# A change to a kernel

A Trainium2 kernel in raw Bass. Each change is traced through the code before it is run; then its result is given, and at the end why.

## The inputs

From the reference program:

~~~python
D_MODEL = 1024
BATCH = 1
SEQ = 512
DEPTH = 2
GRID_W = 64
CTX_LEN = 256
N_MIXERS = 3
DN_ALPHA = (2 * DEPTH) ** 0.25
DN_BETA = (8 * DEPTH) ** -0.25
LN_EPS = 1e-5
RK_HEAD = 64
RK_HEADS = D_MODEL // RK_HEAD
RK_DECAY_LORA = 64
RK_ICLR_LORA = 64
RK_GATE_LORA = 128
RK_DECAY_SCALE = math.exp(-0.5)
RK_GN_EPS = 64e-5
POOL_WINDOWS = (2, 4, 8, 16)
POOL_GROUP = D_MODEL // len(POOL_WINDOWS)
GDN_HEAD = 128
GDN_HEADS = D_MODEL // GDN_HEAD
GDN_CONV = 4
GDN_CHUNK = 64
GDN_NORM_EPS = 1e-6
GDN_IN = 4 * D_MODEL + 4 * GDN_HEADS
D_FF = 2816
N_EXPERTS = 8
TOP_K = 2
D_FF_EXPERT = 1408
N_RWKV_LAYERS = len(range(0, DEPTH, N_MIXERS))
N_POOL_LAYERS = len(range(1, DEPTH, N_MIXERS))
N_GDN_LAYERS = len(range(2, DEPTH, N_MIXERS))
N_DENSE_LAYERS = len(range(0, DEPTH, 2))
N_MOE_LAYERS = len(range(1, DEPTH, 2))
DEPTH_2 = 1
GLA_HEADS = 4
GLA_VAL_WIDTH = D_MODEL // 2
GLA_DV = GLA_VAL_WIDTH // GLA_HEADS
GLA_DK = GLA_DV // 2
GLA_KEY_WIDTH = GLA_HEADS * GLA_DK
def setup_inputs(seed=0):
    out = dict(first_inputs(seed))
    for name, value in second_inputs(seed + 1).items():
        if name != "x":
            out[name + "_2"] = value
    return out
def setup_inputs(seed=0):
    import zlib
    import numpy as np
    out = dict(_drawn_inputs(seed))
    spreads = {}
    factors = {'ctx': 2.813,
     'c_ctx': 2.87,
     'rk_lnx_b': 4.004,
     'moe_router_b': 3.148,
     'gla_norm_w_2': 9.849,
     'router_group_b_2': 12.626,
     'router_expert_b_2': 13.763,
     'final_norm_w_2': 8.029,
     'rk_k_k': 3.644,
     'norm2_w_2': 3.794}
    for name, (base, spread) in spreads.items():
        noise = np.random.default_rng([zlib.crc32(name.encode()), seed]).standard_normal(out[name].shape)
        drawn = base * np.exp(spread * noise) if base else spread * noise
        out[name] = jnp.asarray(drawn.astype(out[name].dtype))
    for name, factor in factors.items():
        out[name] = (out[name] * factor).astype(out[name].dtype)
    return out
~~~

## The kernel

This version passes the check below. Parts that the changes do not touch are left out, as marked.

~~~python
import itertools
import math
from contextlib import ExitStack
import numpy as np
import concourse.bass as bass
from concourse import mybir
F32 = mybir.dt.float32
I32 = mybir.dt.int32
U32 = mybir.dt.uint32
ALU = mybir.AluOpType
ACT = mybir.ActivationFunctionType
AX = mybir.AxisListType
P = 128
D = 1024
KC = D // P
SEQ = 512
# ... lines 17 to 25 left out
RK_HEAD = 64
# ... lines 27 to 116 left out
def build(nc, t, out):
    with ExitStack() as top:
# ... lines 119 to 121 left out
        def sb(name, shape, dt=F32, stack=top):
            return stack.enter_context(nc.sbuf_tensor(name, shape, dt))
        k.sb = sb
        sem = lambda name: Signal(top.enter_context(nc.semaphore(name)))
        dma_sem = lambda name: Signal(top.enter_context(nc.semaphore(name)), 0)
        k.ps = top.enter_context(nc.psum_tensor("ps", [P, 8, 512], F32))
        k.prod_a, k.prod_v, k.free_a, k.free_v = sem("prod_a"), sem("prod_v"), sem("free_a"), sem("free_v")
        k.a_for_t, k.v_for_t, k.a_for_v, k.v_for_a = sem("a_for_t"), sem("v_for_t"), sem("a_for_v"), sem("v_for_a")
# ... lines 130 to 143 left out
        k.square_sums, k.rooted, k.scaled = dma_sem("square_sums"), dma_sem("rooted"), dma_sem("scaled")
# ... lines 145 to 151 left out
        k.eps = sb("eps", [P, 4])
# ... lines 153 to 164 left out
        with ExitStack() as s:
            rest = RestOfModulation(k, s)
            with ExitStack() as s1:
# ... lines 168 to 170 left out
                stage_rwkv_features(k, h, wb, rest)
            stage_key_directions(k, rest)
# ... lines 173 to 188 left out
def stage_modulation(k, h, next_wb):
    wide = 2 * D
    groups = wide // 512
    with ExitStack() as s:
# ... lines 193 to 196 left out
        rows = k.sb("mod_rows", [P, 512], stack=s)
# ... lines 198 to 202 left out
        with k.nc.Block() as block:
# ... lines 204 to 214 left out
                    sp.sem_inc(signal.sem, Signal.HEAD)
                sp.wait_ge(k.loaded[0].sem, k.loaded[0].at(16))
            @block.scalar
            def _(act):
                act.wait_ge(vec_landed, 16)
                for z, name in enumerate(("c", "c_ctx")):
                    act.activation(th[:, z, :], k.v(name), ACT.Tanh, scale=0.5)
                act.drain().then_inc(cond_tanh, 1)
                act.wait_ge(sums_ps, 1)
                for g in range(2, 4):
                    act.activation(rows[32 * g:32 * g + 2, :], k.ps[32 * g:32 * g + 2, 0, :], ACT.Copy)
                act.drain().then_inc(rows_ready, 1)
            @block.vector
            def _(dve):
                for n, eps in enumerate((RK_GN_EPS, LN_EPS, RMS_EPS, 1.0)):
                    dve.memset(k.eps[:, n:n + 1], eps)
                for w in k.router_w.values():
                    dve.memset(w[:, :, :], 0.0)
                dve.memset(rows[:, :], 0.0)
                dve.wait_ge(cond_tanh, 1)
                for z, name in enumerate(("c", "c_ctx")):
                    dve.scalar_tensor_tensor(c2[:, :, z], th[:, z, :], 1.0, k.v(name), ALU.add, ALU.mult)
                dve.drain()
                dve.tensor_scalar(c2[:, :, :], c2[:, :, :], 0.5, None, ALU.mult)
                dve.drain().then_inc(cond_ready, 1)
                dve.wait_ge(sums_ps, 1)
                for g in range(2):
                    dve.tensor_copy(rows[32 * g:32 * g + 2, :], k.ps[32 * g:32 * g + 2, 0, :])
                dve.drain().then_inc(rows_ready, 1)
                dve.wait_ge(mod_turned, 1)
                dve.tensor_tensor(
                    k.mod[:, 0, 0:2 * KC, :].rearrange("p (g o) z -> p g o z", o=4),
                    k.ps[:, 1, 0:32].rearrange("p (o g z) -> p g o z", g=4, z=2),
                    k.v("ada_b0")[:, 0:2 * KC].rearrange("p (g o) -> p g o", o=4)
                    .unsqueeze(3).to_broadcast([P, 4, 4, 2]), ALU.add)
                dve.drain()
                m = k.mod[:, 0, KC:2 * KC, :]
                dve.tensor_scalar(m, m, 1.0, None, ALU.add)
            @block.tensor
            def _(pe):
                picked = k.square("ident").rearrange("p (g r) -> p g r", g=4)[:, :, 0:2]
                pe.wait_ge(cond_ready, 1)
                for c in range(KC):
                    pe.wait_ge(ada_landed[c], 16)
                    for g in range(groups):
                        mm = pe.matmul(k.ps[32 * g:32 * g + 2, 0, :], c2[:, c, :], wb[:, c, g * 512:(g + 1) * 512],
                                       start=c == 0, stop=c == KC - 1)
                mm.then_inc(sums_ps, 1)
                pe.wait_ge(sq_landed, 16)
                pe.wait_ge(rows_ready, 2)
                for o in range(4):
                    mm = pe.matmul(k.ps[:, 1, o * 8:(o + 1) * 8], rows[:, o * P:(o + 1) * P], picked, start=True, stop=True)
                mm.then_inc(mod_turned, 1)
    k.loaded[0].base += 16
class RestOfModulation:
    BLOCK = 512
    RING = 3
    def __init__(self, k, stack):
        self.k, self.wide, self.skipped = k, 4 * D, 2 * D
        self.part_sum = k.sb("ada_rest_sum", [P, self.wide], stack=stack)
        self.landed = k.rest_landed
        self.used, self.summed, self.turned = (own_signal(k, stack, f"rest_{n}") for n in ("used", "summed", "turned"))
        self.pieces = KC * self.wide // self.BLOCK
    def columns(self, n):
        at = n // KC * self.BLOCK
        return slice(at, at + self.BLOCK)
    def load(self, pool, ring, n):
        rows, at = n % KC * P, self.skipped + self.columns(n).start
        if n >= self.RING:
            pool.wait_ge(self.used, n + 1 - self.RING)
        pool.dma_start(ring[:, n % self.RING, :], self.k.t["ada_w"][0, rows:rows + P, at:at + self.BLOCK]).then_inc(
            self.landed[n % self.RING], 16)
    def add(self, dve, ring, n):
        c, dst = n % KC, self.part_sum[:, self.columns(n)]
        dve.wait_ge(self.landed[n % self.RING], 16 * (n // self.RING + 1))
        if c == 0:
            ins = dve.tensor_scalar(dst, ring[:, n % self.RING, :], self.k.c2[:, c, 0:1], None, ALU.mult)
        else:
            ins = dve.scalar_tensor_tensor(dst, ring[:, n % self.RING, :], self.k.c2[:, c, 0:1], dst, ALU.mult, ALU.add)
        ins.then_inc(self.used, 1)
# ... lines 295 to 311 stand in the diff
        dve.tensor_scalar(m, m, 1.0, None, ALU.add)
def stage_rwkv_features(k, h, wb2, rest):
    nc, t = k.nc, k.t
    half = TOK // 2
    with ExitStack() as s:
        xx = k.sb("xx", [P, KC, TOK], stack=s)
        mix = k.sb("mix", [P, 2, KC, TOK], stack=s)
        zero = k.sb("zero", [P, CTX], stack=s)
        slots = [wb2[:, 0, :, :], wb2[:, 1, :, :], k.x[:, :, :]]
        wl = k.sb("wl", [P, 2, KC, P], stack=s)
        vst = k.sb("rkv_out", [P, 4, D], stack=s)
        slot_stored = [own_signal(k, s, f"slot_stored{j}") for j in range(4)]
        st = vst[:, :, 0:TOK]
        RH, WH, KH, VH, AH, GH = range(6)
        order = [RH, KH, VH, WH, AH, GH]
        weight_of = {RH: 0, KH: 1, VH: 2}
        groups = {RH: KC, KH: KC, VH: TOK // P, WH: 1, AH: 1, GH: 1}
        first = {}
        for m in order:
            first[m] = sum(groups[q] for q in order[:order.index(m)])
        total = sum(groups.values())
        hid = {WH: 0, AH: 1, GH: 2}
        chunk_mixed = own_signal(k, s, "chunk_mixed")
        ring = k.sb("ada_rest", [P, rest.RING, rest.BLOCK], stack=s)
        added_after = {1: (0, 16), 2: (16, 40), 3: (40, rest.pieces)}
        with nc.Block() as block:
            @block.gpsimd
            def _(pool):
                for n in range(rest.pieces):
                    rest.load(pool, ring, n)
            @block.sync
            def _(sp):
                for n, m in list(enumerate((RH, RH, KH, KH, VH, VH)))[2:]:
                    if n >= 3:
                        used = first[RH if n < 5 else KH] + (8 if n == 4 else 4)
                        sp.wait_ge(k.prod_a.sem, k.prod_a.at(used))
                    src = t["rk_w_rkv"][0, weight_of[m]].rearrange("(c p) n -> p c n", p=P)
                    sp.dma_start(slots[n % 3], src[:, :, n % 2 * 512:(n % 2 + 1) * 512]).then_inc(k.landed[n % 3].sem, 16)
                for n, (m, name) in enumerate(((WH, "rk_w1"), (AH, "rk_a1"), (GH, "rk_g1"))):
                    slot = n % 2
                    if n == 2:
                        sp.wait_ge(k.prod_a.sem, k.prod_a.at(first[AH]))
                    if m == GH:
                        sp.dma_start(wl[:, slot, :, :], t[name][0].rearrange("(c p) n -> p c n", p=P)).then_inc(
                            k.landed[3 + n].sem, 16)
                    else:
                        for z in range(2):
                            sp.dma_start(wl[:, slot, :, z * RK_LORA:(z + 1) * RK_LORA],
                                         t[name][0, z].rearrange("(c p) n -> p c n", p=P)).then_inc(
                                k.landed[3 + n].sem, 16)
                load_routers(k, sp)
            @block.vector
            def _(dve):
                dve.memset(zero[:, :], 0.0)
                dve.drain().then_inc(k.v_for_a.sem, 1)
                def minus(dst, shifted, own):
                    if shifted is None:
                        dve.tensor_scalar(dst, own, -1.0, None, ALU.mult)
                    else:
                        dve.tensor_tensor(dst, shifted, own, ALU.subtract)
                def modulate(c, z):
                    own = slice(CTX, TOK) if z == 0 else slice(0, CTX)
                    dve.tensor_scalar(h[:, c, own], h[:, c, own], k.mod[:, 0, KC + c, z:z + 1], k.mod[:, 0, c, z:z + 1],
                                      ALU.mult, ALU.add)
                def differences(c):
                    grid = lambda m: m[:, c, CTX:TOK].rearrange("p (r w) -> p r w", w=GRID_W)
                    d, g = grid(xx), grid(h)
                    W, R = GRID_W, ROWS
                    if c < KC // 4:
                        minus(d[:, :, 1:W], g[:, :, 0:W - 1], g[:, :, 1:W])
                        minus(d[:, :, 0:1], None, g[:, :, 0:1])
                    elif c < KC // 2:
                        minus(d[:, :, 0:W - 1], g[:, :, 1:W], g[:, :, 0:W - 1])
                        minus(d[:, :, W - 1:W], None, g[:, :, W - 1:W])
                    elif c < 3 * KC // 4:
                        minus(d[:, 1:R, :], g[:, 0:R - 1, :], g[:, 1:R, :])
                        minus(d[:, 0:1, :], None, g[:, 0:1, :])
                    else:
                        minus(d[:, 0:R - 1, :], g[:, 1:R, :], g[:, 0:R - 1, :])
                        minus(d[:, R - 1:R, :], None, g[:, R - 1:R, :])
# ... lines 392 to 414 left out
                for n in range(1, len(order)):
# ... lines 416 to 420 left out
                    for piece in range(*added_after.get(n, (0, 0))):
                        rest.add(dve, ring, piece)
            @block.tensor
            def _(pe):
# ... lines 425 to 431 left out
                                pe.wait_ge(k.free_a.sem, k.free_a.at(g + 1))
                            mm = pe.matmul(k.ps[:, 2 * g, :], slots[half_of_r][:, c, g * P:(g + 1) * P],
                                           mix[:, 0, c, CTX:TOK], start=c == 0, stop=c == KC - 1)
                            if c == KC - 1:
                                mm.then_inc(k.prod_a.sem, 1)
                for n, m in enumerate(order[1:], 1):
                    pe.wait_ge(k.v_for_t.sem, k.v_for_t.at(n))
                    x = mix[:, n % 2, :, :]
                    if m in weight_of:
                        halves = [2 * weight_of[m], 2 * weight_of[m] + 1]
                        for n in halves:
                            pe.wait_ge(k.landed[n % 3].sem, k.landed[n % 3].at(16 * (n // 3 + 1)))
                    else:
                        q = 3 + hid[m]
                        pe.wait_ge(k.landed[q].sem, k.landed[q].at(16 if m == GH else 32))
                    for g in range(groups[m]):
                        number = first[m] + g
                        pe.wait_ge(k.free_a.sem, k.free_a.at(number - 3))
                        for part in range(2):
                            bank = number % 4 * 2 + part
                            for c in range(KC):
                                if m == VH:
                                    lhs, rhs = x[:, c, g * P:(g + 1) * P], slots[halves[part] % 3][:, c, :]
                                    o = k.ps[:, bank, :]
                                else:
                                    lhs = wl[:, hid[m] % 2, c, :] if m in hid else \
                                        slots[halves[g // 4] % 3][:, c, g % 4 * P:g % 4 * P + P]
                                    rhs = x[:, c, part * half:(part + 1) * half]
                                    o = k.ps[:, bank, 0:half]
                                mm = pe.matmul(o, lhs, rhs, start=c == 0, stop=c == KC - 1)
                        mm.then_inc(k.prod_a.sem, 1)
            @block.scalar
            def _(act):
                act.wait_ge(k.v_for_a.sem, k.v_for_a.at(1))
                act.dma_start(k.r_d[:, :, 0:CTX], zero[:, :].unsqueeze(1).to_broadcast([P, KC, CTX])).then_inc(
                    k.loaded[1].sem, 16)
                for m in order:
                    for g in range(groups[m]):
                        number = first[m] + g
                        act.wait_ge(k.prod_a.sem, k.prod_a.at(number + 1))
                        if m == RH:
                            banks = k.ps[:, number % 4 * 2:number % 4 * 2 + 1, :]
                            slot = st[:, number % 4, 0:SEQ]
                        elif m != VH:
                            banks = k.ps[:, number % 4 * 2:number % 4 * 2 + 2, 0:half]
                            slot = st[:, number % 4, :]
                        else:
                            banks = k.ps[:, number % 4 * 2:number % 4 * 2 + 2, :]
                            slot = vst[:, number % 4, :]
                        if number >= 4:
                            act.wait_ge(slot_stored[number % 4], 16 * (number // 4))
                        f = {WH: ACT.Tanh, GH: ACT.Tanh}.get(m, ACT.Copy)
                        act.activation(slot.rearrange("p (a b) -> p a b", a=1 if m == RH else 2), banks, f,
                                       scale=0.5 if m == GH else 1.0)
                        act.drain().then_inc(k.free_a.sem, 1)
                        if m == VH:
                            dst = k.v_d[g * P:(g + 1) * P, :]
                        elif m in hid:
                            dst = k.hid_d[hid[m]]
                        elif m == RH:
                            dst = k.r_d[:, g, CTX:TOK]
                        else:
                            dst = k.k_d[:, g, :]
                        act.dma_start(dst, slot).then_inc(slot_stored[number % 4], 16)
                for j in range(4):
                    act.wait_ge(slot_stored[j], 16 * ((total + 3 - j) // 4))
                act.wait_ge(k.loaded[1].sem, k.loaded[1].at(16))
        k.prod_a.base += total
        k.free_a.base += total
        k.v_for_t.base += len(order) - 1
        k.v_for_a.base += 1
        k.loaded[1].base += 16
        for j in range(5):
            k.landed[j].base += 32
        k.landed[5].base += 16
def stage_key_directions(k, rest):
    nc, t = k.nc, k.t
    half = TOK // 2
    H = D // RK_HEAD
    with ExitStack() as s:
# ... lines 512 to 518 stand in the diff
            def _(sp):
                for n in range(2):
                    sp.dma_start(kk[:, n * 4:n * 4 + 4, :], k.k_d[:, n * 4:n * 4 + 4, :]).then_inc(k.loaded[n].sem, 16)
                sp.dma_start(rows[:, :], t["head_rows"]).then_inc(k.loaded[2].sem, 16)
                for n in range(2):
                    sp.wait_ge(k.v_for_t.sem, k.v_for_t.at(1 + 4 * (n + 1)))
                    sp.dma_start(k.kk_d[:, n * 4:n * 4 + 4, :], kk[:, n * 4:n * 4 + 4, :]).then_inc(k.stored[n].sem, 16)
                for n in range(2):
                    sp.wait_ge(k.stored[n].sem, k.stored[n].at(16))
            @block.vector
            def _(dve):
                for c in range(KC):
# ... lines 531 to 537 stand in the diff
                dve.reciprocal(norm[:, :, :], norm[:, :, :])
                dve.drain().then_inc(k.v_for_t.sem, 1)
                for c in range(KC):
                    dve.wait_ge(k.prod_v.sem, k.prod_v.at(c + 1))
# ... lines 542 to 549 stand in the diff
                    act.activation(sqr[:, c % 2, :], kk[:, c, :], ACT.Square).then_inc(k.a_for_t.sem, 1)
                act.wait_ge(k.prod_a.sem, k.prod_a.at(KC))
# ... lines 552 to 564 stand in the diff
                    for part in range(2):
                        mm = pe.matmul(k.ps[:, 2 + c % 3 * 2 + part, 0:half], rows[:, c * P:(c + 1) * P],
                                       norm[:, part, :], start=True, stop=True)
                    mm.then_inc(k.prod_v.sem, 1)
    for n in range(3):
        k.loaded[n].base += 16
    for n in range(2):
        k.stored[n].base += 16
    k.v_for_a.base += KC
    k.a_for_t.base += KC
    k.a_for_v.base += 1
    k.prod_a.base += KC
    k.prod_v.base += KC
    k.v_for_t.base += 1 + KC
def stage_rwkv_scan(k, y):
    nc, t = k.nc, k.t
    HP = D // P
    LEVELS = (1, 2, 4, 8, 16, 32)
    NL = len(LEVELS)
    NCTX, NLAT = 2 * (CTX // P), 2 * NT
    TILES = NCTX + NLAT
    C = CHUNK
    with ExitStack() as s:
        def sb(name, shape):
            return k.sb(name, shape, stack=s)
        def sem(name):
            return own_signal(k, s, name)
        w2, a2 = sb("w2", [P, 2, D]), sb("a2", [P, 2, 4, P])
        a0h, kah, kar = sb("a0h", [P, 2, KC]), sb("kah", [P, KC]), sb("kar", [P, KC])
        rkk = sb("rkk", [P, 3, KC, P])
        V = sb("V", [P, 3, D])
        hw, ha = sb("hw", [P, P]), sb("ha", [P, P])
        lw = sb("lw", [P, D])
        spare = [k.x[:, 2 * n:2 * n + 2, :].rearrange("p a (c n) -> p (a c) n", n=P) for n in range(4)]
        rate, kappa0, ktil, tmp = spare
        kappa = [kappa0] + [sb(f"kappa{n}", [P, KC, P]) for n in range(2)]
        rr = [sb(f"rr{n}", [P, KC, P]) for n in range(3)]
        pend = sb("pend", [P, 3, KC, 2])
        tok_b, tok_k = sb("tok_b", [P, 2, D]), sb("tok_k", [P, 2, D])
        AT, TT, X, Y = (sb(n, [P, 2 * HP, C]) for n in ("AT", "TT", "X", "Y"))
        BT = sb("BT", [P, 2, 2 * HP, C])
        QT, GT = (sb(n, [P, 2, 2 * HP, C]) for n in ("QT", "GT"))
        wb, ub = sb("wb", [P, D]), sb("ub", [P, D])
        N = sb("N", [P, 2, 3, HP * C])
        beta = rate
        rkk_landed, hid_landed = sem("rkk_landed"), sem("hid_landed")
        v_landed = [sem(f"v_landed{n}") for n in range(3)]
        set_up, weights_in = sem("scan_set_up"), sem("scan_weights_in")
        at_ps, bt_ps, qt_ps, gt_ps = sem("at_ps"), sem("bt_ps"), sem("qt_ps"), sem("gt_ps")
        turned, tok_taken = sem("turned"), sem("tok_taken")
        tt_ready = sem("tt_ready")
        at_sb, bt_sb, qt_sb, gt_sb = sem("at_sb"), sem("bt_sb"), sem("qt_sb"), sem("gt_sb")
        x_ps, masked, change_ps, updated = sem("x_ps"), sem("masked"), sem("change_ps"), sem("updated")
        flipped = sem("flipped")
        decay_ps, rate_ps, sums_ps = sem("decay_ps"), sem("rate_ps"), sem("sums_ps")
        decay_tanh, decayed, rate_tanh, tmp_ready = sem("decay_tanh"), sem("decayed"), sem("rate_tanh"), sem("tmp_ready")
        exped, featured, keys_ready = sem("exped"), sem("featured"), sem("keys_ready")
        bv_ps, w_ps, w_taken = sem("bv_ps"), sem("w_ps"), sem("w_taken")
        u_ps, u_taken = sem("u_ps"), sem("u_taken")
        to_ps, state_new = sem("to_ps"), sem("state_new")
        y_from_state, y_ps, y_added = sem("y_from_state"), sem("y_ps"), sem("y_added")
        def need(engine, signal, count):
            if count > 0:
                engine.wait_ge(signal, count)
        def is_lat(n):
            return n >= NCTX
        def outputs(n):
            return max(0, n + 1 - NCTX)
        def steps(n):
            return 1 if n >= TILES - 2 else 2
        def states(n):
            return sum(steps(m) for m in range(n + 1))
        def first_row(n):
            d = n % 2
            if not is_lat(n):
                i, count, at0 = n // 2, NCTX // 2, 0
            else:
                i, count, at0 = (n - NCTX) // 2, NLAT // 2, CTX
            return at0 + (i if d == 0 else count - 1 - i) * P
        def chunk_of(n, step):
# ... lines 645 to 664 left out
        with nc.Block() as block:
            @block.sync
            def _(sp):
# ... lines 668 to 687 left out
                for d in range(2):
                    sp.dma_start(w2[0:RK_LORA, d, :], t["rk_w2"][0, d]).then_inc(weights_in, 16)
                    sp.dma_start(w2[RK_LORA:RK_LORA + 1, d, :], t["rows"][0:1, d * D:(d + 1) * D]).then_inc(weights_in, 16)
# ... lines 691 to 697 left out
            def _(pe):
# ... lines 699 to 706 left out
                def turn(m, banks):
                    for c in range(KC):
                        mm = pe.transpose(k.ps[:, banks + c // 4, c % 4 * P:c % 4 * P + P], m[:, c, :],
                                          k.square("ident"))
                    mm.then_inc(turned, 1)
# ... lines 712 to 840 left out
                for n in range(-1, TILES + 1):
                    now, nxt, prev = 0 <= n < TILES, n + 1 < TILES, n >= 1
                    if now:
# ... lines 844 to 849 left out
                        turn(ktil, 6)
                        need(pe, state_new, states(n - 2))
                        turn(beta, 4)
# ... lines 853 to 897 left out
            def _(act):
                def take_tokens(n, number, banks, dst):
                    need(act, turned, 2 * n + number + 1)
# ... lines 901 to 1094 left out
def stage_rwkv_out(k, y, wb, w):
    nc, t = k.nc, k.t
    H = D // RK_HEAD
    with ExitStack() as s:
        def sb(name, shape):
            return k.sb(name, shape, stack=s)
# ... lines 1101 to 1105 left out
        rows, rstd = sb("o_rows", [H, D]), sb("o_rstd", [H, SEQ])
        lat = slice(CTX, TOK)
        with nc.Block() as block:
            @block.sync
            def _(sp):
# ... lines 1111 to 1113 left out
                sp.dma_start(rows[:, :], t["head_rows"]).then_inc(k.loaded[7].sem, 16)
# ... lines 1115 to 1176 left out
            def _(act):
# ... lines 1178 to 1182 left out
                act.activation(rstd[:, :], k.ps[0:H, 2, :], ACT.Sqrt, scale=1.0 / RK_HEAD,
                               bias=k.eps[0:H, 0:1]).then_inc(k.a_for_v.sem, 1)
# ... lines 1185 to 1194 left out
            def _(pe):
# ... lines 1196 to 1201 left out
                for c in range(KC):
                    pe.wait_ge(k.a_for_t.sem, k.a_for_t.at(c + 1))
                    pe.matmul(k.ps[0:H, 2, :], k.square("head_of")[:, c * H:(c + 1) * H], sqr[:, c % 2, :],
# ... lines 1205 to 1229 left out
                for c in range(KC):
                    cols = slice(c * P, (c + 1) * P)
                    pe.wait_ge(k.v_for_t.sem, k.v_for_t.at(2 + KC + c - 1))
                    pe.matmul(k.ps[:, 2 + c % 2, :], rows[:, cols], rstd[:, :], start=True, stop=True)
# ... lines 1234 to 1285 left out
class Norm:
    def __init__(self, k, name, g, b, stack, sums_in=0, bank=1, alpha=1.0, own=None):
        self.k, self.g, self.b, self.sums_in, self.bank, self.alpha = k, g, b, sums_in, bank, alpha
# ... lines 1289 to 1307 left out
    def squares(self, act):
        k = self.k
        act.activation(self.root[:, :], k.eps[:, 1:2], ACT.Sqrt)
# ... lines 1311 to 1314 left out
        act.activation(self.rstd[:, :], k.ps[:, self.bank, :], ACT.Sqrt, scale=1.0 / D, bias=k.eps[:, 1:2])
        act.drain().then_inc(k.rooted.sem, 1)
# ... lines 1317 to 1322 left out
    def scale(self, dve, dst=None):
        k = self.k
        dst = k.x if dst is None else dst
        dve.wait_ge(k.rooted.sem, k.rooted.at(1))
# ... lines 1327 to 1347 left out
    def close(self):
# ... lines 1349 to 1354 left out
        k.rooted.base += 1
class RmsNorm:
# ... lines 1357 to 1395 left out
    def squares(self, act):
        k = self.k
        act.activation(self.rstd[:, :], k.ps[:, 0, :], ACT.Sqrt, scale=1.0 / D, bias=k.eps[:, 2:3])
        act.drain().then_inc(k.rooted.sem, 1)
    def modulated(self, act, h):
        pass
    def on_vector(self, dve, h):
        k = self.k
        dve.wait_ge(k.rooted.sem, k.rooted.at(1))
# ... lines 1405 to 1409 left out
    def close_applied(self):
        self.k.h_made.base += KC
        self.k.rooted.base += 1
# ... lines 1413 to 1430 left out
def stage_layer_norm(k, i, j, prefetch=None, late=None):
    g, b = k.v(f"ln_g{i}{j}"), k.v(f"ln_b{i}{j}")
    with ExitStack() as s:
        sqr = k.sb(f"ln_sq{i}{j}", [P, KC, SEQ], stack=s)
        mean, rstd = k.sb(f"ln_m{i}{j}", [P, SEQ], stack=s), k.sb(f"ln_r{i}{j}", [P, SEQ], stack=s)
        with k.nc.Block() as block:
# ... lines 1437 to 1441 left out
            def _(pe):
# ... lines 1443 to 1449 left out
                if late:
                    late.turn(pe)
            @block.vector
            def _(dve):
# ... lines 1454 to 1463 left out
                if late:
                    late.place(dve)
            @block.scalar
            def _(act):
# ... lines 1468 to 1471 left out
                act.activation(rstd[:, :], k.ps[:, 1, :], ACT.Sqrt, scale=1.0 / D, bias=k.eps[:, 1:2])
# ... lines 1473 to 1481 left out
def stage_modulate(k, dst, layer, part):
    with k.nc.Block() as block:
        @block.vector
        def _(dve):
            for c in range(KC):
                dve.tensor_scalar(dst[:, c, :], k.x[:, c, :], k.mod[:, layer, (part + 1) * KC + c, 0:1],
                                  k.mod[:, layer, part * KC + c, 0:1], ALU.mult, ALU.add)
class LateModulation:
    def __init__(self, k, stack):
        self.k, self.wide = k, 6 * D
        self.part_sum = k.sb("ada_part_sum", [P, self.wide], stack=stack)
        self.rows = k.sb("late_rows", [P, 3 * 512], stack=stack)
        self.summed, self.row_sums, self.copied, self.turned, self.cleared = (
            own_signal(k, stack, f"late_{n}") for n in ("summed", "row_sums", "copied", "turned", "cleared"))
    def sum_rows(self, pe):
        k = self.k
        pe.wait_ge(self.summed, 1)
        for b in range(3):
            for g in range(4):
                at = (4 * b + g) * 512
                mm = pe.matmul(k.ps[32 * g:32 * g + 2, 5 + b, :], k.square("ones")[:, 0:2], self.part_sum[:, at:at + 512],
                               start=True, stop=True)
        mm.then_inc(self.row_sums, 1)
    def copy_rows(self, act):
# ... lines 1506 to 1508 left out
        for g in range(4):
            act.activation(self.rows[32 * g:32 * g + 2, :].rearrange("p (a b) -> p a b", a=3),
                           k.ps[32 * g:32 * g + 2, 5:8, :], ACT.Copy)
        act.drain().then_inc(self.copied, 1)
    def turn(self, pe):
        k = self.k
        pe.wait_ge(self.copied, 1)
        picked = k.square("ident").rearrange("p (g r) -> p g r", g=4)[:, :, 0:2]
        for b in range(3):
            for o in range(4):
                at = b * 32 + o * 8
                mm = pe.matmul(k.ps[:, 4, at:at + 8], self.rows[:, b * 512 + o * P:b * 512 + (o + 1) * P], picked,
                               start=True, stop=True)
        mm.then_inc(self.turned, 1)
    def place(self, dve):
        k = self.k
        dve.wait_ge(self.turned, 1)
        m1 = k.mod[:, 1, :, :]
        for b in range(3):
            dve.tensor_tensor(m1[:, b * 16:(b + 1) * 16, :].rearrange("p (g o) z -> p g o z", o=4),
                              k.ps[:, 4, b * 32:(b + 1) * 32].rearrange("p (o g z) -> p g o z", g=4, z=2),
                              k.v("ada_b1")[:, b * 16:(b + 1) * 16].rearrange("p (g o) -> p g o", o=4)
                              .unsqueeze(3).to_broadcast([P, 4, 4, 2]), ALU.add)
        dve.drain()
        for part in (1, 4):
            m = m1[:, part * KC:(part + 1) * KC, :]
            dve.tensor_scalar(m, m, 1.0, None, ALU.add)
        dve.drain()
def stage_ffn(k):
# ... lines 1538 to 1541 left out
    with ExitStack() as s:
# ... lines 1543 to 1550 left out
        with ExitStack() as s1:
# ... lines 1552 to 1563 left out
            with nc.Block() as block:
                @block.gpsimd
                def _(pool):
# ... lines 1567 to 1571 left out
                    for n, (rows, parts) in enumerate(fills):
                        pool.wait_ge(k.prod_a.sem, k.prod_a.at(n + 3))
                        pool.dma_start(rows.rearrange("(p r) n -> p r n", p=parts),
                                       zero[0:parts, :].unsqueeze(1).to_broadcast([parts, rows.shape[0] // parts, D]))\
# ... lines 1576 to 1656 left out
        late, part_sum = k.sb("ada_late", [P, 2, modulation.wide], stack=rows_in), modulation.part_sum
        late_landed = [own_signal(k, s, f"late_landed{j}") for j in range(2)]
        late_used = own_signal(k, s, "late_used")
        with nc.Block() as block:
# ... lines 1661 to 1672 left out
            def _(pe):
                for o in range(KC):
# ... lines 1675 to 1682 left out
                    elif o == KC - 2:
                        modulation.turn(pe)
                sums.total(pe)
            @block.vector
            def _(dve):
                dve.tensor_scalar(k.x[:, :, :], k.x[:, :, :], DN_ALPHA, None, ALU.mult)
                dve.drain()
                dve.memset(modulation.rows[:, :], 0.0)
                dve.drain().then_inc(modulation.cleared, 1)
                gate = k.mod[:, 0, 5 * KC:6 * KC, 0]
                def add_late(c):
                    dve.wait_ge(late_landed[c % 2], 16 * (c // 2 + 1))
                    if c == 0:
                        ins = dve.tensor_scalar(part_sum[:, :], late[:, 0, :], k.c2[:, 0, 0:1], None, ALU.mult)
                    else:
                        ins = dve.scalar_tensor_tensor(part_sum[:, :], late[:, c % 2, :], k.c2[:, c, 0:1], part_sum[:, :],
# ... lines 1699 to 1701 left out
                for o in range(KC):
# ... lines 1703 to 1706 left out
                    if o == KC - 1:
                        modulation.place(dve)
# ... lines 1709 to 1723 left out
        def sb(name, shape):
            return k.sb(name, shape, stack=s)
# ... lines 1726 to 1811 left out
class Routing:
    def __init__(self, k, stack, name, E, B, BO, OVER, nlog, bias_at, grouped, zeros, token_rows, out_d):
# ... lines 1814 to 1819 left out
        def sb(n, shape, dt=F32):
            return k.sb(f"{name}_{n}", shape, dt, stack=stack)
        self.rows_d, self.slots_d = scratch("rows", [SEQ, D]), scratch("slots", [zeros[0] * zeros[1], 1], I32)
# ... lines 1823 to 1836 left out
def overflow(engine, r, body, left_out=None):
# ... lines 1838 to 1860 left out
def overflow_pairs(engine, r, body, left_out=None):
# ... lines 1862 to 1878 left out
def route(k, r, h, norm=None, prefetch=None):
# ... lines 1880 to 1891 left out
    def sb(n, shape, dt=F32, stack=None):
        return k.sb(f"{r.name}_{n}", shape, dt, stack=stack)
    with ExitStack() as s:
        row = sb("row", [P, 2, D], stack=s)
        place, place_b = sb("place", [P, NT, 4], stack=s), sb("place_b", [P, NT, 4], stack=s)
# ... lines 1897 to 1904 left out
        part = sb("part", [P, NT, 8], stack=s)
# ... lines 1906 to 1913 left out
        both = sb("both", [P, NT, E], stack=s)
# ... lines 1915 to 1928 left out
        with nc.Block() as block:
# ... lines 1930 to 2016 left out
            def _(dve):
# ... lines 2018 to 2036 left out
                if grouped:
# ... lines 2038 to 2052 left out
                    for g in range(4):
                        src = log[:, :, 4 + 8 * g:12 + 8 * g]
                        o = lg if g == 0 else part
                        dve.tensor_tensor(o[:, :, :], src, goh[:, :, g:g + 1].to_broadcast([P, NT, 8]), ALU.mult)
                        dve.drain()
                        if g > 0:
                            dve.tensor_tensor(lg[:, :, :], lg[:, :, :], part[:, :, :], ALU.add)
# ... lines 2060 to 2087 left out
                if ranked:
# ... lines 2089 to 2109 left out
                    dve.tensor_copy(place[:, :, 0:1], first_place[:, :].unsqueeze(2))
# ... lines 2111 to 2114 left out
                else:
                    dve.scalar_tensor_tensor(place[:, :, 0:firsts], counted[:, :, 0:firsts], 1.0, both[:, :, 0:firsts],
# ... lines 2117 to 2120 left out
                if R < B:
                    dve.tensor_scalar(place_b[:, :, 0:firsts], place[:, :, 0:firsts], float(-R), None, ALU.add)
                    dve.drain()
                for a, e, skipped, slots in listed:
                    at = (place_b if skipped else place)[:, :, e:e + 1]
# ... lines 2126 to 2214 left out
class Combine:
# ... lines 2216 to 2267 left out
    def turn(self, pe, sums_in):
        k = self.k
        def sums(q):
            pe.wait_ge(k.free_v.sem, k.free_v.at(q + 1))
            for c in range(KC):
                pe.matmul(k.ps[:, sums_in, q * P:(q + 1) * P], k.square("ones"), k.x[:, c, q * P:(q + 1) * P],
                          start=c == 0, stop=c == KC - 1)
        for q in range(NT):
            self.turn_tile(pe, q)
            if q:
                sums(q - 1)
        sums(NT - 1)
# ... lines 2280 to 2286 left out
def combine_and_store(k, r):
    weight = k.v("final_norm")
    with ExitStack() as s:
# ... lines 2290 to 2294 left out
        with k.nc.Block() as block:
# ... lines 2296 to 2323 left out
            def _(act):
                act.activation(rstd[:, 0, 0:1], k.eps[:, 2:3], ACT.Sqrt)
                for q in range(NT):
# ... lines 2327 to 2331 left out
                    act.activation(rstd[:, q % 2, :], k.ps[:, 4 + q % 2, 0:P], ACT.Sqrt, scale=1.0 / D,
                                   bias=k.eps[:, 2:3]).then_inc(k.a_for_v.sem, 1)
# ... lines 2334 to 2347 left out
def stage_hier(k, h, rms):
# ... lines 2349 to 2353 left out
    with ExitStack() as keep:
        def sb(n, shape, dt=F32, stack=keep):
            return k.sb(f"hier_{n}", shape, dt, stack=stack)
# ... lines 2357 to 2364 left out
        with ExitStack() as blocks:
# ... lines 2366 to 2410 left out
            with nc.Block() as block:
# ... lines 2412 to 2527 left out
                def _(act):
                    def tanh(dst, bank):
                        return act.activation(dst, k.ps[:, bank, 0:256], ACT.Tanh, scale=0.5)
                    def turned(dst):
# ... lines 2532 to 2540 left out
                    def body(i):
# ... lines 2542 to 2544 left out
                        turned(actT[:, 0, :, :]).then_inc(over_actT, 1)
# ... lines 2546 to 2553 left out
                    for e in range(E):
# ... lines 2555 to 2557 left out
                        turned(actT[:, e % 2, :, :]).then_inc(actT_ready, 1)
# ... lines 2559 to 2604 left out
def stage_first_moe(k):
    nc, t = k.nc, k.t
    E, F, B, T = 8, 1408, 152, 76
    BO, TO, OB = 256, 128, 8
    HB, EARLY = 64, 2
# ... lines 2610 to 2612 left out
    SLABS = [min(4, FC - n) for n in range(0, FC, 4)]
    PIECES = 3 * len(SLABS)
    ROUNDS = [(0, 3), (3, 6), (6, 8)]
    SMALL = [rank >= 5 for rank in ORDER]
# ... lines 2617 to 2621 left out
    with ExitStack() as keep:
        def sb(n, shape, dt=F32, stack=keep):
            return k.sb(f"moe_{n}", shape, dt, stack=stack)
# ... lines 2625 to 2633 left out
        def piece_source(j, e):
# ... lines 2635 to 2639 left out
            rows = slice(n * 512, n * 512 + SLABS[n] * P)
            return w2[bass.ds(e, 1), rows, :].rearrange("a (c p) n -> p (a c) n", p=P)
# ... lines 2642 to 2647 left out
        with ExitStack() as blocks:
# ... lines 2649 to 2671 left out
            def gather_block(pool, b):
                rows = HB if SMALL[b] else T
                for a in range(1 if SMALL[b] else 2):
                    at = 2 * ORDER[b] + a
                    pool.indirect_dma_start(
                        out=xg[0:rows, a, :], out_offset=None, in_=rows_d,
                        in_offset=bass.IndirectOffsetOnAxis(ap=r.slot_token[0:rows, at:at + 1],
# ... lines 2679 to 2704 left out
            with nc.Block() as block:
# ... lines 2706 to 2742 left out
                def _(pe):
# ... lines 2744 to 2860 left out
                    def small_block(b):
# ... lines 2862 to 2867 left out
                        def turn(n):
                            u = UNITS[b] + n
                            pe.wait_ge(h_ready, u + 1)
                            turn_few(n, few_act[:, u % 2, :]).then_inc(few_turned, 1)
# ... lines 2872 to 2889 left out
                        turn(0)
                        hidden(2)
                        y_before(2)
                        turn(1)
                        y_before(3)
                        products(range(0, 8))
                        turn(2)
# ... lines 2897 to 2940 left out
                    joined.turn(pe, 4)
                @block.scalar
                def _(act):
# ... lines 2944 to 2979 left out
                    def small_block(b):
# ... lines 2981 to 2985 left out
                        def turned(n):
# ... lines 2987 to 2997 left out
                        turned(0)
                        hidden(2)
                        y_before(2)
                        turned(1)
                        y_before(3)
                        turned(2)
# ... lines 3004 to 3098 left out
def stage_rms_norm(k, dst, weight, sync=None):
    name = dst.name
    with ExitStack() as s:
        sqr, rstd = k.sb(f"rms_sq_{name}", [P, KC, SEQ], stack=s), k.sb(f"rms_r_{name}", [P, SEQ], stack=s)
        with k.nc.Block() as block:
# ... lines 3104 to 3106 left out
            def _(act):
# ... lines 3108 to 3110 left out
                act.activation(rstd[:, :], k.ps[:, 0, :], ACT.Sqrt, scale=1.0 / D, bias=k.eps[:, 2:3]).then_inc(
# ... lines 3112 to 3130 left out
def stage_in_projection(k, fm, tm, lr):
# ... lines 3132 to 3134 left out
    with ExitStack() as s:
# ... lines 3136 to 3150 left out
        with nc.Block() as block:
# ... lines 3152 to 3184 left out
            def _(act):
# ... lines 3186 to 3191 left out
                act.activation(rms[:, :], k.ps[:, 7, :], ACT.Sqrt, scale=1.0 / D, bias=k.eps[:, 2:3])
# ... lines 3193 to 3225 left out
def stage_mixers(k, qk, gg, gv, lr, q_, k_, v, mixed, wb, w):
# ... lines 3227 to 3233 left out
    with ExitStack() as s:
        def sb(name, shape):
            return k.sb(name, shape, stack=s)
# ... lines 3237 to 3248 left out
        S = sb("gl_S", [P, 2, 3, KK * GLA_DV])
# ... lines 3250 to 3255 left out
        with nc.Block() as block:
            @block.sync
            def _(sp):
                for d, n in enumerate(("gla_fwd_gate_w_2", "gla_bwd_gate_w_2")):
                    sp.dma_start(wg[32 * d:32 * d + GLA_RANK, :], t[n][0]).then_inc(gates_in, 16)
                    sp.dma_start(wg[32 * d + GLA_RANK:32 * d + K1, :],
                                 t["rows"][0:1, 2 * D + d * GLA_KEY:2 * D + (d + 1) * GLA_KEY]).then_inc(gates_in, 16)
# ... lines 3263 to 3271 left out
            def _(pe):
                def turn(n):
                    need(pe, turned_taken, n - 3)
                    pe.matmul(k.ps[:, 4 + n % 4, :], k.square("rope"), (q_, k_)[n // HC][:, n % HC, :], start=True,
                              stop=True).then_inc(turned_ps, 1)
                for n in range(4):
                    turn(n)
                pe.wait_ge(gates_in, 64)
                for q in range(NT):
                    for d in range(2):
                        rows = slice(32 * d, 32 * d + K1)
                        mm = pe.matmul(k.ps[:, 2 * d + q // 2, q % 2 * GLA_KEY:(q % 2 + 1) * GLA_KEY],
                                       lr[rows, q * P:(q + 1) * P], wg[rows, :], start=True, stop=True)
                mm.then_inc(gates_ps, 1)
                for n in range(4, 2 * HC):
                    turn(n)
# ... lines 3288 to 3307 left out
            def _(act):
# ... lines 3309 to 3313 left out
                act.activation(la[:, :, :], az[:, :, :], ACT.Ln, bias=k.eps[:, 3:4])
# ... lines 3315 to 3324 left out
        def place(st):
            d, i = st % 2, st // 2
            return d, i if d == 0 else NT - 1 - i
# ... lines 3328 to 3333 left out
        with nc.Block() as block:
            @block.tensor
            def _(pe):
                def sums(st):
                    d, q = place(st)
# ... lines 3339 to 3344 left out
                def scores_and_states(st):
                    d, q = place(st)
# ... lines 3347 to 3356 left out
                    for step in range(2):
                        rows = slice(chunk(d, step) * 64, chunk(d, step) * 64 + 64)
                        for h in range(GLA_HEADS):
                            at = 256 + h // 2 * P
                            mm = pe.matmul(k.ps[half(h), 1 + step, at:at + P], kend[d][rows, h * 64:(h + 1) * 64],
                                           gv[rows, q, h * P:(h + 1) * P], start=True, stop=True)
                    mm.then_inc(scores_ps, 1)
                def outputs(st):
                    d, q = place(st)
# ... lines 3366 to 3378 left out
                def att_scores(m):
                    c, q = m // NT, m % NT
                    need(pe, scaled, m)
                    for part in range(2):
                        keys = slice(part * 256, part * 256 + 256)
# ... lines 3384 to 3423 left out
            def _(act):
                def exponentials(st):
                    d, q = place(st)
# ... lines 3427 to 3433 left out
                def keys(st):
                    need(act, ends_ps, st + 1)
                    act.activation(kend[place(st)[0]][:, :], k.ps[:, 0, 0:GLA_KEY], ACT.Copy).then_inc(ends_taken, 1)
# ... lines 3437 to 3472 left out
            def _(dve):
                def features(st):
                    d, q = place(st)
# ... lines 3476 to 3488 left out
                def mask(st):
                    d, q = place(st)
# ... lines 3491 to 3497 left out
                def states(st):
                    d, q = place(st)
# ... lines 3500 to 3509 left out
                def add_output(st):
                    d, q = place(st)
# ... lines 3512 to 3542 left out
        squared, tanhed, square_ps, rooted = sem("squared"), sem("tanhed"), sem("square_ps"), sem("rooted")
        with nc.Block() as block:
            @block.scalar
            def _(act):
# ... lines 3547 to 3550 left out
                act.activation(mz[:, :, :], k.ps[:, 0:GLA_HEADS, :], ACT.Sqrt, scale=1.0 / GLA_DV, bias=k.eps[:, 2:3])
                act.drain().then_inc(rooted, 1)
# ... lines 3553 to 3559 left out
            def _(dve):
                dve.wait_ge(tanhed, 1)
                dve.scalar_tensor_tensor(az[:, :, :], az[:, :, :], 1.0, gg, ALU.add, ALU.mult)
                dve.wait_ge(rooted, 1)
# ... lines 3564 to 3589 left out
def lay_out(inputs):
    a = {n: np.ascontiguousarray(inputs[n]) for n in WEIGHTS}
    both = np.concatenate([np.asarray(inputs["ctx"])[0], np.asarray(inputs["x"])[0]], axis=0)
# ... lines 3593 to 3609 left out
    a["rows"] = np.concatenate([np.asarray(inputs[n]).reshape(1, -1) for n in
# ... lines 3611 to 3633 left out
~~~

## The check

Each version is built for the chip and then run in the instruction-level simulator with its race detector on. The run must end, and the outputs must be finite and agree with the reference within bounds. A version can fail by a data race, a semaphore race, a deadlock, NaN or inf, wrong values, a read of memory that it has not written, or a refusal by the build. The simulator fills memory that was never written with NaN and refuses most reads of bytes that still belong to an earlier tile.

## Change 1, to the kernel above

~~~diff
--- before.py
+++ after.py
@@ -295,17 +295,17 @@
         done = dve.drain()
         if n == self.pieces - 1:
             done.then_inc(self.summed, 1)
-    def turn(self, pe, at):
+    def turn(self, pe, at, part):
         pe.wait_ge(self.summed, 1)
-        for q in range(4 * KC):
-            mm = pe.matmul(self.k.ps[:, at, 2 * q:2 * q + 2], self.part_sum[:, q * P:(q + 1) * P],
+        for q in range(2 * KC * part, 2 * KC * (part + 1)):
+            mm = pe.matmul(self.k.ps[:, at, 384 + 2 * q:384 + 2 * q + 2], self.part_sum[:, q * P:(q + 1) * P],
                            self.k.square("ones")[:, 0:2], start=True, stop=True)
         mm.then_inc(self.turned, 1)
     def place(self, dve, at):
         k = self.k
-        dve.wait_ge(self.turned, 1)
+        dve.wait_ge(self.turned, 2)
         dve.tensor_tensor(k.mod[:, 0, 2 * KC:6 * KC, :],
-                          k.ps[:, at, 0:8 * KC].rearrange("p (q z) -> p q z", z=2),
+                          k.ps[:, at, 384:384 + 8 * KC].rearrange("p (q z) -> p q z", z=2),
                           k.v("ada_b0")[:, 2 * KC:6 * KC].unsqueeze(2).to_broadcast([P, 4 * KC, 2]), ALU.add)
         dve.drain()
         m = k.mod[:, 0, 4 * KC:5 * KC, :]
@@ -512,7 +512,7 @@
         kk = k.sb("kk", [P, KC, TOK], stack=s)
         sqr = k.sb("kk_sq", [P, 2, TOK], stack=s)
         norm = k.sb("kk_norm", [H, 2, half], stack=s)
-        rows = k.sb("kk_rows", [H, D], stack=s)
+        rows, rooted = k.sb("kk_rows", [H, D], stack=s), k.sb("kk_rooted", [P, 1], stack=s)
         halves = lambda m: m.rearrange("p (a b) -> p a b", a=2)
         with nc.Block() as block:
             @block.sync
@@ -531,7 +531,6 @@
                     dve.wait_ge(k.loaded[c // 4].sem, k.loaded[c // 4].at(16))
                     dve.tensor_scalar(kk[:, c, :], kk[:, c, :], k.v("k_k")[:, c:c + 1], None, ALU.mult).then_inc(
                         k.v_for_a.sem, 1)
-                rest.place(dve, 7)
                 dve.wait_ge(k.a_for_v.sem, k.a_for_v.at(1))
                 dve.tensor_scalar(norm[:, :, :], norm[:, :, :], 1e-12, None, ALU.max)
                 dve.drain()
@@ -542,8 +541,10 @@
                     b = 2 + c % 3 * 2
                     dve.tensor_tensor(halves(kk[:, c, :]), halves(kk[:, c, :]), k.ps[:, b:b + 2, 0:half],
                                       ALU.mult).then_inc(k.v_for_t.sem, 1)
+                rest.place(dve, 1)
             @block.scalar
             def _(act):
+                act.activation(rooted[:, :], k.eps[:, 0:1], ACT.Sqrt)
                 for c in range(KC):
                     act.wait_ge(k.v_for_a.sem, k.v_for_a.at(c + 1))
                     act.wait_ge(k.prod_a.sem, k.prod_a.at(c - 1))
@@ -552,13 +553,14 @@
                 act.activation(norm[:, :, :], k.ps[0:H, 0:2, 0:half], ACT.Sqrt).then_inc(k.a_for_v.sem, 1)
             @block.tensor
             def _(pe):
-                rest.turn(pe, 7)
+                rest.turn(pe, 1, 0)
                 for c in range(KC):
                     pe.wait_ge(k.a_for_t.sem, k.a_for_t.at(c + 1))
                     for part in range(2):
                         mm = pe.matmul(k.ps[0:H, part, 0:half], k.square("head_of")[:, c * H:(c + 1) * H],
                                        sqr[:, c % 2, part * half:(part + 1) * half], start=c == 0, stop=c == KC - 1)
                     mm.then_inc(k.prod_a.sem, 1)
+                rest.turn(pe, 1, 1)
                 pe.wait_ge(k.loaded[2].sem, k.loaded[2].at(16))
                 for c in range(KC):
                     pe.wait_ge(k.v_for_t.sem, k.v_for_t.at(max(1, c - 1)))
~~~

### Trace

1. The diff in order.
   - `turn` gains `part`. It runs 16 of the 32 q values and writes bank `at` at column 384 + 2q.
   - `place` waits for `turned` 2 and reads columns 384 to 447 of bank `at`.
   - `rows` gets a neighbour, `kk_rooted` [P, 1].
   - `rest.place(dve, 7)` leaves its spot before the `a_for_v` wait and becomes `rest.place(dve, 1)` at the end of the Vector program.
   - ScalarE gets an opening `Sqrt` from `k.eps` into `rooted`.
   - TensorE calls `rest.turn(pe, 1, 0)` before the head sums and `rest.turn(pe, 1, 1)` between them and the `loaded[2]` wait.

2. Ranges of `turn`. KC = 8. Part 0 gives q = 0..15, columns 384 to 415. Part 1 gives q = 16..31, columns 416 to 447. First trip: q = 0, `part_sum[:, 0:128]`, columns 384:386. Last: q = 31, `part_sum[:, 3968:4096]`, columns 446:448. The tensor is 4 * D = 4096 wide and the bank holds 512 fp32, so both ends fit. Each output is 128 partitions by 2 columns, from fp32 SBUF operands, which is legal for TensorE.

3. Do these columns overlap the head sums? TOK is CTX + SEQ = 256 + 512 = 768, which agrees with the slices `CTX:TOK` and the [P, 4, D] slot cut to TOK. So half = 384, and the sums occupy columns 0 to 383 of banks 0 and 1 on partitions 0 to 15. Columns are disjoint from 384 up.

4. Do the `start=True` flags break a sum? The Trainium skill's PSUM page says such a matmul clears the written bits of the whole 2 KiB bank over the quadrants written, leaving data alone. Part 0 is issued in full before c = 0, whose own matmul has `start=True`. For c = 1 to 7 no other matmul comes between. Part 1 follows c = 7, when nothing accumulates in bank 1 any more. The c = 0 matmul clears the bits of columns 384 to 415, but nothing accumulates there and the data stays. The values survive.

5. Count of `turned`. Part 0's last matmul adds 1 and part 1's adds 1, so `place` is satisfied by exactly 2, after both. `summed` rises once, with the drain after the last piece in the features block, and both parts wait for the same value 1. Neither wait can be met by a wrong increment.

6. Could the later `place` deadlock? TensorE reaches part 1 after c = 7, which needs `a_for_t` 8. ScalarE's squares need `v_for_a` 8 and `prod_a` at c - 1. Vector gives `v_for_a` without any dependence on `turned`. After part 1 TensorE supplies `prod_v` 1..8, Vector finishes its loop, then meets `turned` 2, long since reached. There is no cycle.

7. The new ScalarE instruction reads `k.eps[:, 0:1]`, memset by Vector in `stage_modulation`, an earlier block, and writes 4 bytes per partition of its own tensor. Nothing reads `rooted`. Growth in space is 4 bytes of content. It also runs ahead of the `Square` work without sharing bytes with it.

8. Who touches bank 1 beside the part 0 writes? In this block ScalarE's first PSUM read is `act.activation(norm[:, :, :], k.ps[0:H, 0:2, 0:half], ACT.Sqrt)`, after `act.wait_ge(k.prod_a.sem, k.prod_a.at(KC))`. The eighth head-sum increment follows part 0 in TensorE's order, and the skill's TensorE page says matmuls start and complete in program order. Part 0 is therefore finished before ScalarE reads.

9. And part 1? The question is whether anything holds TensorE until the `Sqrt` read is over. TensorE's order near this point is:
   - c = 7: two matmuls, the second with `mm.then_inc(k.prod_a.sem, 1)`, bringing `prod_a` to base + 8;
   - `pe.wait_ge(self.summed, 1)`, already met since the previous block;
   - sixteen matmuls into `k.ps[:, 1, 416..447]`;
   - only then the `loaded[2]` wait and the `v_for_t` wait.

   ScalarE is released by that same `prod_a` 8. It reads partitions 0 to 15 of banks 0 and 1, 768 elements per partition. Its completion is announced by `a_for_v`, which Vector waits for; Vector then raises `v_for_t`, which TensorE waits for only after part 1. So no chain runs from the `Sqrt` read to part 1, nor from part 1 to the read.

10. Is that harmful with disjoint columns? Part 1 writes partitions 0 to 127, which include quadrant 0, where ScalarE reads partitions 0 to 15. The PSUM page states that a TensorE write and a ScalarE read on one bank and one 32-partition quadrant collide even at disjoint columns, and that the hardware neither arbitrates nor stalls. Both engines become free at the same event, so the sixteen short writes fall about when the `Sqrt` is reading. Separate columns do not close this, and TensorE has no wait on the read's completion.

11. Was the removed arrangement free of it? Before, all 32 turns wrote bank 7 first, away from banks 0 and 1, and Vector's `place` came before its `v_for_t` increment, which gates the first spreading matmul; bank 7 is first reused at c = 2. That ordering is no longer needed for bank 7, as no turned value lies there.

12. Vector's read in the new `place`. It waits for `turned` 2, and Vector already passed `a_for_v` 1, so the ScalarE read of bank 1 is over. TensorE's remaining matmuls use banks 2 + c % 3 * 2 + part, that is 2 to 7. Vector's bank 1 access is ordered against both engines. It takes one tensor from PSUM and one from SBUF, which is legal.

13. Readers of `k.mod` parts 2 to 5. In this stage the printed lines read none of them; later readers, such as `gate` in `stage_ffn`, sit in other blocks. The move to the tail of the Vector program ends with an undrained `tensor_scalar` on `k.mod`, in the same form as the end of `stage_modulation`, whose result the next block reads in `modulate`. The lines that close the builder's blocks are not shown; the verdict does not rest on them.

14. Weighing. The arithmetic, counts, flags and progress of the change all hold. One fault remains: part 1's TensorE writes and ScalarE's `Sqrt` read share bank 1, quadrant 0, with no order between them on any schedule. The forecast is a reported PSUM bank conflict in `stage_key_directions`. The remaining doubt is whether the detector compares whole banks or only bytes, since the bytes themselves are disjoint.

Verdict before the run: it fails with a data race (chance of passing: 10 in 100).

### Result

The version failed with a data race.

~~~text
PsumBankConflict: PSUM bank conflict (core 0): Activation READ(ps) and the earlier PE WRITE(ps) both use PSUM bank 1, partitions 0-31, and nothing orders them: the earlier instruction is PE instruction #414 and engine Activation is only synchronized with PE instructions through #404.
Prior Instruction I-1300 :  PE Matmult out=[dt.float32@ps_set+946:[[4096, 128], [1, 2]]] in=[dt.float32@sq_set+128:[[2560, 128], [1, 2]], dt.float32@ada_rest_sum_set+3200:[[4096, 128], [1, 128]]] start_tensor_calc=True stop_tensor_calc=True tile_size=(128, 128) tile_position=(0, 0) 
Current Instruction I-1246 : ACT Activation wait:S[prod_a]>=161 out=[dt.float32@kk_norm_set:[[768, 16], [1, 768]]] in=[dt.float32@ps_set:[[4096, 16], [512, 2], [1, 384]], 0, 1, 0] func=ActivationFunctionType.Sqrt  update:S[a_for_v]++1
~~~

## Trying a fix

Steps 9 and 10 found it. PE #414 writes at 946 = 512 + 434, column 434 of bank 1, so q = 25 in part 1; the `Sqrt` read waits only for `prod_a` 161. TensorE must wait for that read before part 1, and `a_for_v` is its completion count.

~~~diff
--- before.py
+++ after.py
@@ -561,4 +561,5 @@
                                        sqr[:, c % 2, part * half:(part + 1) * half], start=c == 0, stop=c == KC - 1)
                     mm.then_inc(k.prod_a.sem, 1)
+                pe.wait_ge(k.a_for_v.sem, k.a_for_v.at(1))
                 rest.turn(pe, 1, 1)
                 pe.wait_ge(k.loaded[2].sem, k.loaded[2].at(16))
~~~

Part 1 now starts only after the `Sqrt` has completed its read of banks 0 and 1. That read needs `prod_a` 8, issued before the new wait, so no cycle arises. The block raises `a_for_v` once and its base already moves by 1. Vector's later bank 1 read stays ordered by `turned` 2 and `a_for_v`. What remains is a fault hidden behind this one, for instance in left-out lines around the end of the block. Chance of passing: 90 in 100.

The patched version passed the check.

The run confirms that the wait on `a_for_v` removes the conflict and that no other fault follows in the simulator; the patched version was not run on a chip. It cures the fault and keeps the whole change, giving up only the overlap of part 1 with the `Sqrt`. Placing part 1 after TensorE's first `v_for_t` wait would supply the same order, since Vector raises that signal after its `a_for_v` wait.

## Why change 1 failed

The Trainium skill's PSUM page gives the deciding rule: two engines are kept apart by bank and 32-partition quadrant, not by column. Before the change the turned values lay in bank 7, which the `Sqrt` does not read, so no wait on that read was needed. By the same page, overlapping accesses would raise `PSUM_COLLISION` on a chip and can corrupt the read; not run there.

The trace in hindsight. The forecast was right. Steps 9 and 10 decided it and both hold. The result settles step 14's doubt "whether the detector compares whole banks or only bytes": it reports a conflict for accesses whose bytes differ. Step 8's claim that part 0 is ordered before the read agrees with the message, which has ScalarE synchronized through the last head-sum matmul. Step 13 left unseen block-closing lines aside, and the pass of the patched version raised nothing there.

To carry over. When matmuls are added to free columns of a bank that another engine reads or writes, check that something orders the two wherever they share the bank and a 32-partition quadrant, especially for matmuls issued after the increment that releases the reader.
